# A change to a kernel

A Trainium2 kernel in Tile. Each change is traced through the code before it is run; then its result is given, and at the end why.

## The inputs

From the reference program:

~~~python
D_MODEL = 1024
BATCH = 1
SEQ = 2048
DEPTH = 1
D_INNER = 2 * D_MODEL
M_WIDTH = D_INNER // 2
M_HEADS = 4
M_DV = M_WIDTH // M_HEADS
M_DQK = M_DV // 2
M_QK = M_HEADS * M_DQK
M_CHUNK = 128
GATE_CAP = 15.0
S_WIDTH = D_INNER - M_WIDTH
S_HEADDIM = 64
S_HEADS = S_WIDTH // S_HEADDIM
S_GROUPS = 2
S_STATE = 128
S_CONV = 4
S_CHUNK = 128
S_CONV_CH = S_WIDTH + 2 * S_GROUPS * S_STATE
EPS = 1e-6
IN_SIZES = (M_QK, M_QK, M_WIDTH, M_HEADS, M_HEADS, M_WIDTH, M_WIDTH, S_WIDTH, S_CONV_CH, S_HEADS)
D_IN_PROJ = sum(IN_SIZES)
SPLIT_POINTS = tuple(int(p) for p in np.cumsum(IN_SIZES)[:-1])
kernel_name = "hymba_mlstm_ssd_parallel_heads"
_first_inputs = setup_inputs
~~~

The reference program's inputs, by name, type and shape:

~~~text
x: float32 [1, 2048, 1024]
norm_w: float32 [1, 1024]
w_in: float32 [1, 1024, 6680]
b_igate: float32 [1, 4]
b_fgate: float32 [1, 4]
conv_w: float32 [1, 1536, 4]
conv_b: float32 [1, 1536]
dt_bias: float32 [1, 16]
a_log: float32 [1, 16]
d_skip: float32 [1, 16]
mlstm_norm_w: float32 [1, 1024]
ssd_norm_w: float32 [1, 1024]
w_out: float32 [1, 2048, 1024]
final_norm_w: float32 [1024]
~~~

## The kernel

This version passes the check below.

~~~python
from contextlib import ExitStack
import concourse.bass as bass
import concourse.tile as tile
from concourse import mybir
from concourse._compat import with_exitstack
from concourse.masks import make_identity
F32 = mybir.dt.float32
F32R = mybir.dt.float32r
AF = mybir.ActivationFunctionType
ALU = mybir.AluOpType
PSUM = bass.MemoryType.PSUM
DRAM = bass.MemoryType.DRAM
P = 128
DM = 1024
KT = DM // P
SEQ = 2048
SEG = 512
NSEG = SEQ // SEG
NCH = SEG // P
NBLK = SEQ // P
MH = 4
DV = 256
SH = 16
SG = 2
HPG = SH // SG
HD = 64
GW = HPG * HD
CAP = 15.0
EPS = 1e-6
OFF_Q, OFF_K, OFF_V, OFF_I, OFF_O, OFF_ZM, OFF_ZS, OFF_X, OFF_DT = (
    0, 512, 1024, 2048, 2056, 3080, 4104, 5128, 6664)
OFF_B = OFF_X + 1024
OFF_C = OFF_B + 256
NG = 24
NEARLY = 4
NEG = -1.0e30
ONE = (DV * EPS) ** 0.5
LOG1P = [2.0 / (2 * i + 1) for i in range(8)]
PHASES = ["h0", "h1", "g0", "h2", "h3", "g1"]
def bc(ap, n):
    return ap.unsqueeze(len(ap.shape)).broadcast_to(list(ap.shape) + [n])
@with_exitstack
def hybrid_layer(ctx, tc, x, norm_w, w_in, b_igate, b_fgate, conv_w, conv_b, dt_bias,
                 a_log, d_skip, mlstm_norm_w, ssd_norm_w, w_out, final_norm_w, out):
    nc = tc.nc
    ctx.enter_context(tc.manual_schedule(engines={mybir.EngineType.PE}))
    x, out = x[0], out[0]
    w_in, w_out = w_in[0], w_out[0]
    dram = ctx.enter_context(tc.tile_pool(name="dram", bufs=1, space=DRAM))
    cst = ctx.enter_context(tc.tile_pool(name="cst", bufs=1))
    psp = ctx.enter_context(tc.tile_pool(name="psp", bufs=3, space=PSUM))
    psr = ctx.enter_context(tc.tile_pool(name="psr", bufs=5, space=PSUM))
    def pj_tile():
        return psp.tile([P, 512], F32, tag="pj", name="pj")
    def rc_tile():
        return psr.tile([P, 512], F32, tag="rc", name="rc")
    ident = cst.tile([P, P], F32, name="ident")
    make_identity(nc, ident)
    ones = cst.tile([P, P], F32, name="ones")
    nc.vector.memset(ones, 1.0)
    tri = cst.tile([P, P], F32, name="tri")
    nc.gpsimd.affine_select(out=tri, in_=ones, pattern=[[1, P]], compare_op=ALU.is_ge,
                            fill=0.0, base=0, channel_multiplier=-1)
    maskneg = cst.tile([P, P], F32, name="maskneg")
    nc.vector.tensor_scalar(maskneg, tri, -NEG, NEG, op0=ALU.mult, op1=ALU.add)
    mhalf = cst.tile([P, 1], F32, name="mhalf")
    nc.vector.memset(mhalf, -0.5)
    nwc = cst.tile([P, KT], F32, name="nwc")
    nc.sync.dma_start(nwc, norm_w[0].rearrange("(k p) -> p k", p=P))
    gbias = cst.tile([P, NG], F32, name="gbias")
    nc.sync.dma_start(gbias[:, 0:4], b_igate[0].partition_broadcast(P))
    nc.sync.dma_start(gbias[:, 4:8], b_fgate[0].partition_broadcast(P))
    nc.sync.dma_start(gbias[:, 8:24], dt_bias[0].partition_broadcast(P))
    abc = cst.tile([P, SH], F32, name="abc")
    nc.sync.dma_start(abc, a_log[0].partition_broadcast(P))
    nc.scalar.activation(abc, abc, AF.Exp)
    nc.vector.tensor_scalar_mul(abc, abc, -1.0)
    dcol = cst.tile([P, SG, HPG // 2], F32, name="dcol")
    for i in range(2):
        nc.sync.dma_start(dcol[i * HD:(i + 1) * HD],
                          d_skip[0].rearrange("(g r i) -> i g r", g=SG, i=2)[i].partition_broadcast(HD))
    rg = cst.tile([P, NBLK, SG], F32, name="rg")
    cw = cst.tile([P, 12, 4], F32, name="cw")
    nc.sync.dma_start(cw, conv_w[0].rearrange("(t p) k -> p t k", p=P))
    cb = cst.tile([P, 12], F32, name="cb")
    nc.sync.dma_start(cb, conv_b[0].rearrange("(t p) -> p t", p=P))
    nwo = cst.tile([P, 16], F32, name="nwo")
    nc.sync.dma_start(nwo[:, 0:8], mlstm_norm_w[0].rearrange("(t p) -> p t", p=P))
    nc.sync.dma_start(nwo[:, 8:16], ssd_norm_w[0].rearrange("(t p) -> p t", p=P))
    nc.vector.tensor_scalar_mul(nwo[:, 0:8], nwo[:, 0:8], float(DV) ** 0.5)
    halo = cst.tile([P, 12, 3], F32, name="halo")
    nc.vector.memset(halo, 0.0)
    mcar = cst.tile([MH, 1], F32, name="mcar")
    nc.vector.memset(mcar, 0.0)
    mixd = [[dram.tile([P, 2, SEG], F32, name=f"mixh{s}_{h}") for h in range(MH)]
            + [dram.tile([P, 4, SEG], F32, name=f"mixg{s}_{g}") for g in range(SG)]
            for s in range(NSEG)]
    mrowd = [dram.tile([2, MH, SEG], F32, name=f"mrow{s}") for s in range(NSEG)]
    arowd = [dram.tile([NCH, SH, P], F32, name=f"arow{s}") for s in range(NSEG)]
    yd = [dram.tile([P, 512], F32, name=f"yd{b}") for b in range(NEARLY)]
    w8p = ctx.enter_context(tc.tile_pool(name="w8p", bufs=12))
    rawp = ctx.enter_context(tc.tile_pool(name="rawp", bufs=3))
    def w8_tile(nm):
        return w8p.tile([P, 4, 512], F32R, tag="w8", name=nm)
    def load_block(cols):
        n = sum(c[1] for c in cols)
        hi, lo = [], []
        for hf in range(2):
            th, tl = w8_tile("whi"), w8_tile("wlo")
            for q in range(2):
                k0 = hf * 4 + q * 2
                raw = rawp.tile([P, 2, 512], F32, tag="raw", name="raw")
                o = 0
                for (c0, w) in cols:
                    nc.sync.dma_start(
                        raw[:, :, o:o + w],
                        w_in[k0 * P:(k0 + 2) * P, c0:c0 + w].rearrange("(k p) c -> p k c", p=P))
                    o += w
                nc.scalar.copy(th[:, 2 * q:2 * q + 2, :n], raw[:, :, :n])
                nc.vector.tensor_sub(tl[:, 2 * q:2 * q + 2, :n], raw[:, :, :n],
                                     th[:, 2 * q:2 * q + 2, :n].bitcast(F32))
            hi += [th[:, i, :] for i in range(4)]
            lo += [tl[:, i, :] for i in range(4)]
        return hi, lo
    work = ExitStack()
    pp = work.enter_context(tc.tile_pool(name="pp", bufs=1))
    def pt(shape, tag, bufs, nm=None, dt=F32):
        return pp.tile(shape, dt, tag=tag, name=nm or tag, bufs=bufs)
    S = {}
    clock = [0]
    due = []
    def later(n, fn):
        due.append((clock[0] + n, fn))
    def tick(n=1):
        clock[0] += n
        for t, fn in list(due):
            if t <= clock[0]:
                due.remove((t, fn))
                fn()
    def norm_chunk(s, c):
        r0 = s * SEG + c * P
        xt = rawp.tile([P, DM], F32, tag="raw", name="xt")
        nc.sync.dma_start(xt, x[r0:r0 + P, :])
        ss = pt([P, 2], "ss", 3)
        for i in range(2):
            jk = pt([P, 512], "jk", 1, dt=mybir.dt.bfloat16)
            nc.scalar.activation(jk, xt[:, i * 512:(i + 1) * 512], AF.Square,
                                 accum_out=ss[:, i:i + 1])
        rs = pt([P, 1], "rs", 3)
        nc.gpsimd.tensor_tensor(rs, ss[:, 0:1], ss[:, 1:2], op=ALU.add)
        nc.gpsimd.tensor_scalar(rs, rs, 1.0 / DM, EPS, op0=ALU.mult, op1=ALU.add)
        nc.gpsimd.tensor_tensor(rs, rs, mhalf, op=ALU.pow)
        nc.vector.tensor_scalar_mul(xt, xt, rs)
        S["x", s, c] = xt
    def norm_ahead(s, n):
        for c in range(n):
            norm_chunk(s, c)
            yield
    def prep_seg(s):
        hi = [w8_tile("hhi") for _ in range(2)]
        lo = [w8_tile("hlo") for _ in range(2)]
        S[s, "hi"] = [hi[k // 4][:, k % 4, :] for k in range(KT)]
        S[s, "lo"] = [lo[k // 4][:, k % 4, :] for k in range(KT)]
        for c in range(NCH):
            if ("x", s, c) not in S:
                norm_chunk(s, c)
            xt = S.pop(("x", s, c))
            for hf in range(2):
                ps = pj_tile()
                for i in range(4):
                    k = hf * 4 + i
                    nc.tensor.transpose(ps[:, i * P:(i + 1) * P], xt[:, k * P:(k + 1) * P], ident)
                d = slice(c * P, (c + 1) * P)
                for i in range(4):
                    k = hf * 4 + i
                    nc.scalar.activation(hi[hf][:, i, d], ps[:, i * P:(i + 1) * P], AF.Copy,
                                         scale=nwc[:, k:k + 1])
                    nc.vector.scalar_tensor_tensor(lo[hf][:, i, d], ps[:, i * P:(i + 1) * P],
                                                   nwc[:, k:k + 1], hi[hf][:, i, d].bitcast(F32),
                                                   op0=ALU.mult, op1=ALU.subtract)
            yield
    def ch_group(s, ps, W, col):
        hh, hl = S[s, "hi"], S[s, "lo"]
        whi, wlo = W
        c = slice(col, col + P)
        for k in range(KT):
            nc.tensor.matmul(ps, lhsT=whi[k][:, c], rhs=hh[k], start=(k == 0), stop=False)
            nc.tensor.matmul(ps, lhsT=whi[k][:, c], rhs=hl[k], start=False, stop=False)
            nc.tensor.matmul(ps, lhsT=wlo[k][:, c], rhs=hh[k], start=False, stop=(k == KT - 1))
            if k == KT // 2 - 1:
                yield
    def tk_group(s, ps, c, W, col, n):
        hh, hl = S[s, "hi"], S[s, "lo"]
        whi, wlo = W
        t = slice(c * P, (c + 1) * P)
        w = slice(col, col + n)
        for k in range(KT):
            nc.tensor.matmul(ps, lhsT=hh[k][:, t], rhs=whi[k][:, w], start=(k == 0), stop=False)
            nc.tensor.matmul(ps, lhsT=hh[k][:, t], rhs=wlo[k][:, w], start=False, stop=False)
            nc.tensor.matmul(ps, lhsT=hl[k][:, t], rhs=whi[k][:, w], start=False, stop=(k == KT - 1))
            if k == KT // 2 - 1 and n == 512:
                yield
    def gates(s, graw):
        y = pt([P, NCH, 20], "y", 1)
        li = pt([P, NCH, MH], "li", 1)
        th = pt([P, NCH, 8], "th", 1)
        nc.scalar.activation(th, graw[:, :, 0:8], AF.Tanh, scale=1.0 / CAP)
        nc.vector.tensor_scalar_mul(li, th[:, :, 0:4], CAP)
        nc.vector.tensor_scalar_mul(y[:, :, 0:4], th[:, :, 4:8], -CAP)
        nc.vector.tensor_copy(y[:, :, 4:20], graw[:, :, 8:24])
        yf = y.rearrange("p c n -> p (c n)")
        e = pt([P, NCH * 20], "ge", 1)
        nc.vector.scalar_tensor_tensor(e, yf, -1.0, yf, op0=ALU.mult, op1=ALU.max)
        nc.scalar.activation(e, e, AF.Exp, scale=-1.0)
        z = pt([P, NCH * 20], "gz", 1)
        nc.vector.tensor_scalar_add(z, e, 2.0)
        nc.vector.reciprocal(z, z)
        nc.vector.tensor_mul(z, z, e)
        z2 = pt([P, NCH * 20], "gz2", 1)
        nc.vector.tensor_mul(z2, z, z)
        pl = pt([P, NCH * 20], "gpl", 1)
        nc.vector.tensor_scalar_mul(pl, z2, LOG1P[7])
        for i in range(6, 0, -1):
            nc.vector.scalar_tensor_tensor(pl, pl, LOG1P[i], z2, op0=ALU.add, op1=ALU.mult)
        nc.vector.scalar_tensor_tensor(pl, pl, LOG1P[0], z, op0=ALU.add, op1=ALU.mult)
        sp = pt([P, NCH, 20], "sp", 2)
        nc.vector.scalar_tensor_tensor(sp.rearrange("p c n -> p (c n)"), yf, 0.0, pl,
                                       op0=ALU.max, op1=ALU.add)
        cs = pt([P, NCH, 20], "cs", 1)
        nc.vector.tensor_scalar_mul(cs[:, :, 0:4], sp[:, :, 0:4], -1.0)
        nc.vector.tensor_mul(cs[:, :, 4:20], sp[:, :, 4:20],
                             abc.unsqueeze(1).broadcast_to([P, NCH, SH]))
        yield
        ps = rc_tile()
        n = NCH * 20
        csf = cs.rearrange("p c n -> p (c n)")
        nc.tensor.matmul(ps[:, 0:n], lhsT=tri, rhs=csf, start=True, stop=True)
        nc.tensor.matmul(ps[:, 128:128 + n], lhsT=ones, rhs=csf, start=True, stop=True)
        cum = pt([P, NCH, 20], "cum", 2)
        nc.vector.tensor_copy(cum.rearrange("p c n -> p (c n)"), ps[:, 0:n])
        tot = pt([P, NCH, 20], "tot", 1)
        nc.vector.tensor_copy(tot.rearrange("p c n -> p (c n)"), ps[:, 128:128 + n])
        yield
        ps = rc_tile()
        for c in range(NCH):
            nc.tensor.transpose(ps[0:SH, c * P:(c + 1) * P], cum[:, c, 4:20], ident)
        aT = pt([SH, SEG], "bc", 5)
        nc.vector.tensor_copy(aT, ps[0:SH, :])
        nc.sync.dma_start(arowd[s].rearrange("c h l -> h c l"), aT.rearrange("h (c l) -> h c l", l=P))
        rows = []
        for src in (lambda c: cs[:, c, 0:4], lambda c: li[:, c, :], lambda c: cum[:, c, 0:4]):
            ps = rc_tile()
            for c in range(NCH):
                nc.tensor.transpose(ps[0:MH, c * P:(c + 1) * P], src(c), ident)
            t = pt([MH, SEG], "bc", 5)
            nc.vector.tensor_copy(t, ps[0:MH, :])
            rows.append(t)
        yield
        lfT, liT, bT = rows
        mp = pt([MH, NCH], "mp", 1)
        nc.vector.tensor_copy(mp[:, 0:1], mcar)
        nc.vector.tensor_tensor_scan(lfT, lfT, liT, mcar, op0=ALU.add, op1=ALU.max)
        mT = lfT
        nc.vector.tensor_copy(mp[:, 1:NCH], mT.rearrange("h (c l) -> h c l", l=P)[:, 0:NCH - 1, P - 1])
        nc.vector.tensor_copy(mcar, mT[:, SEG - 1:SEG])
        nc.vector.tensor_sub(bT, bT, mT)
        nc.sync.dma_start(mrowd[s][0], bT)
        nc.vector.tensor_tensor(liT.rearrange("h (c l) -> h c l", l=P),
                                bT.rearrange("h (c l) -> h c l", l=P), bc(mp, P), op=ALU.add)
        nc.scalar.activation(liT, liT, AF.Exp)
        nc.sync.dma_start(mrowd[s][1], liT)
        yield
        ps = rc_tile()
        for c in range(NCH):
            nc.tensor.transpose(ps[:, c * MH:(c + 1) * MH], mT[:, c * P:(c + 1) * P], ident[0:MH, 0:MH])
        emj = pt([P, NCH, MH], "emj", 2)
        nc.scalar.activation(emj.rearrange("p c h -> p (c h)"), ps[:, 0:NCH * MH], AF.Exp, scale=-2.0)
        nc.vector.tensor_scalar_mul(emj, emj, DV * EPS)
        u = pt([P, NCH, MH], "u", 2)
        nc.vector.tensor_sub(u, li, cum[:, :, 0:4])
        dend = pt([P, NCH, SH], "dend", 2)
        nc.vector.tensor_sub(dend, tot[:, :, 4:20], cum[:, :, 4:20])
        nc.scalar.activation(dend, dend, AF.Exp)
        nc.vector.tensor_mul(dend, dend, sp[:, :, 4:20])
        cdec = pt([P, NCH, SH], "cdec", 2)
        nc.scalar.activation(cdec, tot[:, :, 4:20], AF.Exp)
        S[s, "g"] = dict(sp=sp, cum=cum, emj=emj, u=u, dend=dend, cdec=cdec)
        yield
    def proj_head(s, h):
        qT = pt([P, SEG], "pa", 4, "qT")
        kT = pt([P, SEG], "pa", 4, "kT")
        v = pt([P, NCH, DV + 1], "p4", 6, "v")
        gt = pt([P, NCH, DV], "p4", 6, "gt")
        nc.gpsimd.memset(v[:, :, DV:DV + 1], ONE)
        S[s, h] = (qT, kT, v, gt)
        q0, v0 = (OFF_Q + h * P, P), (OFF_V + h * DV, DV)
        k0 = (OFF_K + h * P, P)
        def values(W):
            for c in range(0, NCH, 2):
                ps = pj_tile()
                for i in range(2):
                    yield from tk_group(s, ps[:, i * DV:(i + 1) * DV], c + i, W, 2 * P, DV)
                    if i == 0:
                        yield
                nc.scalar.copy(v[:, c:c + 2, 0:DV], ps.rearrange("p (a b) -> p a b", b=DV))
                yield
        def values_gates(W):
            graw = pt([P, NCH, NG], "graw", 1)
            for c in range(NCH):
                ps = pj_tile()
                n = DV + NG
                yield from tk_group(s, ps[:, 0:n], c, W, 0, n)
                nc.scalar.copy(v[:, c, 0:DV], ps[:, 0:DV])
                nc.vector.tensor_add(graw[:, c, :], ps[:, DV:n], gbias)
                if c == NCH - 1:
                    gq.append(gates(s, graw))
                yield
        def opens(W):
            for c in range(NCH):
                ps = pj_tile()
                yield from tk_group(s, ps, c, W, 0, 512)
                sg = pt([P, 512], "sg", 2)
                nc.scalar.activation(sg, ps, AF.Sigmoid)
                nc.vector.tensor_mul(gt[:, c, :], ps[:, DV:], sg[:, DV:])
                nc.gpsimd.tensor_mul(gt[:, c, :], gt[:, c, :], sg[:, 0:DV])
                yield
        def keys(W):
            for i, t in enumerate((qT, kT)):
                ps = pj_tile()
                yield from ch_group(s, ps, W, i * P)
                if i == 0:
                    nc.scalar.activation(t, ps, AF.Copy, scale=float(P) ** -0.5)
                else:
                    nc.scalar.copy(t, ps)
                yield
        ozm = [(OFF_O + h * DV, DV), (OFF_ZM + h * DV, DV)]
        if h == 0:
            yield from values_gates(load_block([v0, (OFF_I, 8), (OFF_DT, SH)]))
            yield from opens(load_block(ozm))
            yield from keys(load_block([q0, k0]))
        else:
            yield from opens(load_block(ozm))
            W = load_block([q0, k0, v0])
            yield from values(W)
            yield from keys(W)
    def proj_group(s, g):
        xs = [pt([P, 2, SEG], "p4", 6, "xs") for _ in range(2)]
        zg = [pt([P, 2, SEG], "p4", 6, "zg") for _ in range(2)]
        bT = pt([P, SEG], "pa", 4, "bT")
        cT = pt([P, SEG], "pa", 4, "cT")
        S[s, "s", g] = (xs, zg, bT, cT)
        def conv(W, jobs):
            for (i, t, dst) in jobs:
                ps = pj_tile()
                yield from ch_group(s, ps, W, i * P)
                raw = pt([P, SEG + 3], "cv", 2)
                nc.gpsimd.tensor_copy(raw[:, 0:3], halo[:, t, :])
                nc.scalar.copy(raw[:, 3:SEG + 3], ps)
                nc.gpsimd.tensor_copy(halo[:, t, :], raw[:, SEG:SEG + 3])
                nc.vector.tensor_scalar(dst, raw[:, 0:SEG], cw[:, t, 0:1], cb[:, t:t + 1],
                                        op0=ALU.mult, op1=ALU.add)
                for j in range(1, 4):
                    nc.vector.scalar_tensor_tensor(dst, raw[:, j:j + SEG], cw[:, t, j:j + 1], dst,
                                                   op0=ALU.mult, op1=ALU.add)
                sg = pt([P, 512], "sg", 2)
                nc.scalar.activation(sg, dst, AF.Sigmoid)
                nc.gpsimd.tensor_mul(dst, dst, sg)
                yield
        yield from conv(load_block([(OFF_X + g * GW, GW)]),
                        [(i, g * 4 + i, xs[i // 2][:, i % 2, :]) for i in range(4)])
        yield from conv(load_block([(OFF_B + g * P, P), (OFF_C + g * P, P)]),
                        [(0, 8 + g, bT), (1, 10 + g, cT)])
        W = load_block([(OFF_ZS + g * GW, GW)])
        for i in range(4):
            ps = pj_tile()
            yield from ch_group(s, ps, W, i * P)
            dst = zg[i // 2][:, i % 2, :]
            nc.scalar.activation(dst, ps, AF.Sigmoid)
            nc.vector.tensor_mul(dst, dst, ps)
            yield
    def rec_head(s, h):
        qT, kT, v, gt = S.pop((s, h))
        G = S[s, "g"]
        nn = DV + 1
        nm = pt([P, SEG], "bc", 5, "nm")
        nc.sync.dma_start(nm, mrowd[s][0, h].partition_broadcast(P))
        isc = pt([P, SEG], "bc", 5, "isc")
        nc.sync.dma_start(isc, mrowd[s][1, h].partition_broadcast(P))
        w = pt([P, NCH], "wt", 2)
        nc.vector.tensor_add(w, G["u"][:, :, h], nm.rearrange("p (c l) -> p c l", l=P)[:, :, P - 1])
        nc.scalar.activation(w, w, AF.Exp)
        E = pt([P, SEG], "bc", 5, "E")
        for c in range(NCH):
            d = slice(c * P, (c + 1) * P)
            nc.vector.scalar_tensor_tensor(E[:, d], nm[:, d], G["u"][:, c, h:h + 1], maskneg,
                                           op0=ALU.add, op1=ALU.min)
        nc.scalar.activation(E, E, AF.Exp)
        qp = pt([P, SEG], "t2", 7, "qp")
        nc.vector.tensor_mul(qp, qT, isc)
        L = {}
        def scores(c):
            d = slice(c * P, (c + 1) * P)
            ps = rc_tile()
            nc.tensor.matmul(ps[:, 0:P], lhsT=kT[:, d], rhs=qT[:, d], start=True, stop=True)
            nc.tensor.transpose(ps[:, P:2 * P], kT[:, d], ident)
            st = pt([P, P], "sm", 6, "st")
            nc.vector.tensor_mul(st, ps[:, 0:P], E[:, d])
            kw = pt([P, P], "sm", 6, "kw")
            nc.scalar.activation(kw, ps[:, P:2 * P], AF.Copy, scale=w[:, c:c + 1])
            L["s", c] = (st, kw)
        def memory(c):
            d = slice(c * P, (c + 1) * P)
            st, kw = L.pop(("s", c))
            C = S.get(("C", h))
            nps = rc_tile()
            nc.tensor.matmul(nps[:, 0:nn], lhsT=st, rhs=v[:, c, :], start=True, stop=C is None)
            if C is not None:
                nc.tensor.matmul(nps[:, 0:nn], lhsT=qp[:, d], rhs=C, start=False, stop=True)
            cps = rc_tile()
            nc.tensor.matmul(cps[:, 0:nn], lhsT=kw, rhs=v[:, c, :], start=True, stop=True)
            if C is None:
                C = S["C", h] = pt([P, nn], f"C{h}", 1, "C")
                nc.vector.tensor_copy(C, cps[:, 0:nn])
            else:
                nc.vector.scalar_tensor_tensor(C, C, isc[:, c * P + P - 1:c * P + P], cps[:, 0:nn],
                                               op0=ALU.mult, op1=ALU.add)
            dn = pt([P, 1], "dn", 3)
            nc.vector.tensor_copy(dn, nps[:, DV:nn])
            nc.vector.scalar_tensor_tensor(dn, dn, dn, G["emj"][:, c, h:h + 1],
                                           op0=ALU.mult, op1=ALU.max)
            jk = pt([P, 512], "jk", 1, dt=mybir.dt.bfloat16)
            sq = pt([P, 1], "sq", 3)
            nc.scalar.activation(jk[:, 0:DV], nps[:, 0:DV], AF.Square, accum_out=sq)
            nc.gpsimd.tensor_tensor(sq, dn, sq, op=ALU.add)
            nc.gpsimd.tensor_tensor(sq, sq, mhalf, op=ALU.pow)
            mx = pt([P, DV], "mx", 2)
            nc.vector.scalar_tensor_tensor(mx, nps[:, 0:DV], sq, gt[:, c, :], op0=ALU.mult, op1=ALU.mult)
            L["m", c] = mx
        def turn(c):
            mx = L.pop(("m", c))
            if c % 2 == 0:
                L["t"] = rc_tile()
            mps = L["t"]
            mv = mps.rearrange("p (a c l) -> p a c l", a=2, c=2)
            for i in range(2):
                nc.tensor.transpose(mv[:, i, c % 2, :], mx[:, i * P:(i + 1) * P], ident)
            if c % 2 == 1:
                ms = pt([P, 512], "ms", 2)
                nc.scalar.copy(ms, mps)
                nc.sync.dma_start(mixd[s][h][:, :, (c - 1) * P:(c + 1) * P],
                                  ms.rearrange("p (a t) -> p a t", a=2))
        yield
        scores(0)
        yield
        for c in range(NCH):
            memory(c)
            later(3, lambda c=c: turn(c))
            if c + 1 < NCH:
                scores(c + 1)
            yield
    def rec_group(s, g):
        xs, zg, bT, cT = S.pop((s, "s", g))
        G = S[s, "g"]
        hs = slice(g * HPG, (g + 1) * HPG)
        ws = slice(4 + g * HPG, 4 + (g + 1) * HPG)
        v3 = "p (r e) -> p r e"
        L = {}
        def decay(c):
            E = pt([P, HPG, P], "e4", 2, "E")
            nc.sync.dma_start(E, arowd[s][c, hs, :].partition_broadcast(P))
            nc.gpsimd.tensor_tensor(E, E, bc(G["cum"][:, c, ws], P), op=ALU.subtract)
            nc.vector.tensor_scalar_min(E, E, 0.0)
            nc.scalar.activation(E, E, AF.Exp)
            L["E", c] = E
            ea = pt([P, 4, P], "bc", 5, "ea")
            for i in range(2):
                nc.sync.dma_start(ea[i * HD:(i + 1) * HD],
                                  arowd[s][c, g * HPG + i:(g + 1) * HPG:2, :].partition_broadcast(HD))
            nc.scalar.activation(ea, ea, AF.Exp)
            L["ea", c] = ea
        def tokens(c):
            d = slice(c * P, (c + 1) * P)
            cps = rc_tile()
            nc.tensor.matmul(cps[:, 0:P], lhsT=bT[:, d], rhs=cT[:, d], start=True, stop=True)
            nc.tensor.transpose(cps[:, P:2 * P], bT[:, d], ident)
            xps = rc_tile()
            for i in range(4):
                nc.tensor.transpose(xps[:, i * P:(i + 1) * P], xs[i // 2][:, i % 2, d], ident)
            xdt = pt([P, GW], "t2", 7, "xdt")
            nc.vector.tensor_tensor(xdt.rearrange(v3, e=HD), xps.rearrange(v3, e=HD),
                                    bc(G["sp"][:, c, ws], HD), op=ALU.mult)
            bt = pt([P, P], "sm", 6, "bt")
            nc.scalar.copy(bt, cps[:, P:2 * P])
            cbm = pt([P, P], "sm", 6, "cbm")
            nc.vector.tensor_mul(cbm, cps[:, 0:P], tri)
            xw = pt([P, GW], "t2", 7, "xw")
            nc.vector.tensor_tensor(xw.rearrange(v3, e=HD), xps.rearrange(v3, e=HD),
                                    bc(G["dend"][:, c, hs], HD), op=ALU.mult)
            E = L["E", c]
            nc.vector.tensor_mul(E, E, cbm.unsqueeze(1).broadcast_to([P, HPG, P]))
            L["a", c] = (bt, xdt, xw)
        def states(c):
            d = slice(c * P, (c + 1) * P)
            bt, xdt, xw = L["a", c]
            ea = L.pop(("ea", c))
            t1 = pt([P, 4, P], "t2", 7, "t1")
            H = S.get(("H", g))
            if H is not None:
                ops = rc_tile()
                for i in range(4):
                    nc.tensor.matmul(ops[:, i * P:(i + 1) * P], lhsT=H[:, i * P:(i + 1) * P],
                                     rhs=cT[:, d], start=True, stop=True)
                nc.vector.tensor_mul(t1, ops.rearrange("p (a l) -> p a l", l=P), ea)
                for i in range(4):
                    nc.vector.scalar_tensor_tensor(t1[:, i, :], xs[i // 2][:, i % 2, d],
                                                   dcol[:, g, i:i + 1], t1[:, i, :],
                                                   op0=ALU.mult, op1=ALU.add)
            else:
                for i in range(4):
                    nc.vector.tensor_scalar_mul(t1[:, i, :], xs[i // 2][:, i % 2, d], dcol[:, g, i:i + 1])
            sps = rc_tile()
            nc.tensor.matmul(sps, lhsT=bt, rhs=xw, start=True, stop=True)
            if H is None:
                H = S["H", g] = pt([P, GW], f"H{g}", 1, "H")
                nc.vector.tensor_copy(H, sps)
            else:
                nc.gpsimd.tensor_tensor(H.rearrange(v3, e=HD), H.rearrange(v3, e=HD),
                                        bc(G["cdec"][:, c, hs], HD), op=ALU.mult)
                nc.vector.tensor_add(H, H, sps)
            L["t1", c] = t1
        def outs(c):
            bt, xdt, xw = L.pop(("a", c))
            E = L.pop(("E", c))
            y = L.pop(("t1", c))
            yps = rc_tile()
            for r in range(HPG):
                o = (r % 2) * HD
                nc.tensor.matmul(yps[o:o + HD, (r // 2) * P:(r // 2 + 1) * P],
                                 lhsT=xdt[:, r * HD:(r + 1) * HD], rhs=E[:, r, :],
                                 start=True, stop=True, tile_position=(0, o))
            nc.vector.tensor_add(y, yps.rearrange("p (a l) -> p a l", l=P), y)
            ms = pt([P, 4, P], "ms", 2)
            for i in range(2):
                nc.vector.tensor_mul(ms[:, 2 * i:2 * i + 2, :], y[:, 2 * i:2 * i + 2, :],
                                     zg[i][:, :, c * P:(c + 1) * P])
            nc.sync.dma_start(mixd[s][MH + g][:, :, c * P:(c + 1) * P], ms)
            nc.scalar.activation(y, ms, AF.Square)
            nc.gpsimd.tensor_add(y[:, 0:2, :], y[:, 0:2, :], y[:, 2:4, :])
            q = pt([P, P], "sm", 6, "q")
            nc.gpsimd.tensor_add(q, y[:, 0, :], y[:, 1, :])
            L["q", c] = q
        def turn(c):
            q = L.pop(("q", c))
            ps = rc_tile()
            nc.tensor.matmul(ps[:, 0:1], lhsT=q, rhs=ones[:, 0:1], start=True, stop=True)
            r = rg[:, s * NCH + c, g:g + 1]
            nc.vector.tensor_scalar(r, ps[:, 0:1], 1.0 / GW, EPS, op0=ALU.mult, op1=ALU.add)
            nc.gpsimd.tensor_tensor(r, r, mhalf, op=ALU.pow)
        decay(0)
        yield
        tokens(0)
        yield
        for c in range(NCH):
            states(c)
            if c + 1 < NCH:
                decay(c + 1)
            yield
            outs(c)
            later(5, lambda c=c: turn(c))
            if c + 1 < NCH:
                tokens(c + 1)
            yield
    def proj(s, ph):
        return proj_head(s, int(ph[1])) if ph[0] == "h" else proj_group(s, int(ph[1]))
    def rec(s, ph):
        return rec_head(s, int(ph[1])) if ph[0] == "h" else rec_group(s, int(ph[1]))
    def chain(*gs):
        for g in gs:
            yield from g
    gq = []
    def step(q):
        while q:
            try:
                next(q[0])
                return
            except StopIteration:
                q.pop(0)
    def weave(a, n, prev, nrec, hooks=(), n0=0, r0=0):
        done = 0
        for i, _ in enumerate(a):
            tick()
            if i in hooks:
                step(gq)
            if i < n0:
                want = (i + 1) * r0 // n0
            else:
                want = r0 + ((i + 1 - n0) * (nrec - r0)) // (n - n0)
            while prev is not None and done < want:
                next(prev, None)
                done += 1
        if prev is not None:
            for _ in prev:
                pass
    NSLOT = {"h": 16, "g": 20}
    NREC = {"h": 5, "g": 9}
    def mesh(a, n, b, at):
        for i, _ in enumerate(a):
            if i in at:
                next(b, None)
            yield
        for _ in b:
            pass
    for _ in prep_seg(0):
        pass
    prev, nrec = None, 0
    for s in range(NSEG):
        for ph in PHASES:
            a, n = proj(s, ph), NSLOT[ph[0]]
            hooks = (4, 7, 9, 11, 13) if ph == PHASES[0] else ()
            if ph == PHASES[-1] and s + 1 < NSEG:
                a = mesh(a, n, prep_seg(s + 1), (14, 15, 16, 18))
            weave(a, n, prev, nrec, hooks)
            while gq:
                step(gq)
            prev, nrec = rec(s, ph), NREC[ph[0]]
            next(prev)
    wo = {}
    def load_out(n, q, alloc):
        th, tl = alloc("wohi"), alloc("wolo")
        for j in range(2):
            raw = rawp.tile([P, 2, 512], F32, tag="raw", name="raw")
            k0 = q * 4 + j * 2
            nc.sync.dma_start(raw, w_out[k0 * P:(k0 + 2) * P, n * 512:(n + 1) * 512]
                              .rearrange("(k p) c -> p k c", p=P))
            for m in range(2):
                t = 2 * j + m
                sc = nwo[:, k0 + m:k0 + m + 1]
                nc.scalar.activation(th[:, t, :], raw[:, m, :], AF.Copy, scale=sc)
                nc.vector.scalar_tensor_tensor(tl[:, t, :], raw[:, m, :], sc, th[:, t, :].bitcast(F32),
                                               op0=ALU.mult, op1=ALU.subtract)
        wo[q, n] = (th, tl)
    def load_mix(b, halves, alloc):
        s, c = b // NCH, b % NCH
        d = slice(c * P, (c + 1) * P)
        mh, ml = alloc("mh"), alloc("ml")
        for i, m in enumerate(halves):
            if i == 0:
                for h in range(MH):
                    nc.sync.dma_start(m[:, 2 * h:2 * h + 2, :], mixd[s][h][:, :, d])
            else:
                for g in range(SG):
                    nc.sync.dma_start(m[:, 4 * g:4 * g + 4, :], mixd[s][MH + g][:, :, d])
            w = slice(i * 8, (i + 1) * 8)
            nc.scalar.copy(mh[:, w, :], m)
            nc.vector.tensor_sub(ml[:, w, :], m, mh[:, w, :].bitcast(F32))
        return mh, ml
    def out_half(b, n, mh, ml, xt):
        for (k0, k1, g) in ((0, 8, None), (8, 12, 0), (12, 16, 1)):
            ps = pj_tile()
            for k in range(k0, k1):
                wh, wl = (t[:, k % 4, :] for t in wo[k // 4, n])
                nc.tensor.matmul(ps, lhsT=mh[:, k, :], rhs=wh, start=(k == k0), stop=False)
                nc.tensor.matmul(ps, lhsT=mh[:, k, :], rhs=wl, start=False, stop=False)
                nc.tensor.matmul(ps, lhsT=ml[:, k, :], rhs=wh, start=False, stop=(k == k1 - 1))
            if g is None:
                nc.vector.tensor_add(xt, ps, xt)
            else:
                nc.vector.scalar_tensor_tensor(xt, ps, rg[:, b, g:g + 1], xt, op0=ALU.mult, op1=ALU.add)
            yield
    def raw_half(nm):
        return rawp.tile([P, 8, P], F32, tag="raw", name=nm)
    def w8_mix(nm):
        return w8p.tile([P, 16, P], F32R, tag="w8", name=nm)
    def early(b, alloc):
        mh, ml = load_mix(b, [raw_half("mt") for _ in range(2)], alloc)
        xt = rawp.tile([P, 512], F32, tag="raw", name="xe")
        nc.sync.dma_start(xt, x[b * P:(b + 1) * P, 0:512])
        for _ in out_half(b, 0, mh, ml, xt):
            yield
        nc.sync.dma_start(yd[b], xt)
    next(prev)
    for q in range(4):
        load_out(0, q, w8_tile)
        next(prev)
        tick(2)
    for _ in chain(early(0, w8_mix), early(1, w8_mix)):
        next(prev, None)
        tick(2)
    for _ in prev:
        tick(2)
    tick(9)
    work.close()
    fin = ctx.enter_context(tc.tile_pool(name="fin", bufs=1))
    def fw8_tile(nm):
        return fin.tile([P, 4, 512], F32R, tag="fw8", name=nm, bufs=8)
    def fin_mix(nm):
        return fin.tile([P, 16, P], F32R, tag=nm, name=nm)
    for b in range(2, NEARLY):
        for _ in early(b, w8_mix if b % 2 else fin_mix):
            pass
        for q in range(2 * b - 4, 2 * b - 2):
            load_out(1, q, fw8_tile)
    fwbc = fin.tile([P, DM], F32, name="fwbc")
    nc.sync.dma_start(fwbc, final_norm_w.partition_broadcast(P))
    for b in range(NBLK):
        xt = rawp.tile([P, DM], F32, tag="raw", name="fx")
        if b < NEARLY:
            nc.sync.dma_start(xt[:, 0:512], yd[b])
            nc.sync.dma_start(xt[:, 512:], x[b * P:(b + 1) * P, 512:])
        else:
            nc.sync.dma_start(xt, x[b * P:(b + 1) * P, :])
        mt = [fin.tile([P, 8, P], F32, tag="mt", name="mt", bufs=2) for _ in range(2)]
        mh, ml = load_mix(b, mt, w8_mix if b % 2 else fin_mix)
        sq = fin.tile([P, 2], F32, tag="fsq", name="fsq", bufs=2)
        for n in range(2):
            cs = slice(n * 512, (n + 1) * 512)
            if n == 1 or b >= NEARLY:
                for _ in out_half(b, n, mh, ml, xt[:, cs]):
                    pass
            jk = fin.tile([P, 512], mybir.dt.bfloat16, tag="fjk", name="fjk", bufs=1)
            nc.scalar.activation(jk, xt[:, cs], AF.Square, accum_out=sq[:, n:n + 1])
        rs = fin.tile([P, 1], F32, tag="frs", name="frs", bufs=2)
        nc.gpsimd.tensor_tensor(rs, sq[:, 0:1], sq[:, 1:2], op=ALU.add)
        nc.gpsimd.tensor_scalar(rs, rs, 1.0 / DM, EPS, op0=ALU.mult, op1=ALU.add)
        nc.gpsimd.tensor_tensor(rs, rs, mhalf, op=ALU.pow)
        nc.vector.scalar_tensor_tensor(xt, xt, rs, fwbc, op0=ALU.mult, op1=ALU.mult)
        nc.sync.dma_start(out[b * P:(b + 1) * P, :], xt)
_INS = ['x', 'norm_w', 'w_in', 'b_igate', 'b_fgate', 'conv_w', 'conv_b', 'dt_bias', 'a_log',
        'd_skip', 'mlstm_norm_w', 'ssd_norm_w', 'w_out', 'final_norm_w']
def kernel(**inputs):
    import numpy as np
    import concourse.bacc as bacc
    from concourse.bass_utils import run_bass_kernel_spmd
    nc = bacc.Bacc("TRN2", target_bir_lowering=False, num_devices=1)
    arrays, args = {}, []
    for name in _INS:
        a = np.ascontiguousarray(inputs[name])
        arrays[f"in_{name}"] = a
        args.append(nc.dram_tensor(f"in_{name}", a.shape, mybir.dt.from_np(a.dtype),
                                   kind="ExternalInput").ap())
    args.append(nc.dram_tensor("out_0", (1, SEQ, DM), F32, kind="ExternalOutput").ap())
    with tile.TileContext(nc) as tc:
        hybrid_layer(tc, *args)
    r = run_bass_kernel_spmd(nc, [arrays], core_ids=[0])
    return r.results[0]["out_0"]
~~~

## The check

Each version is built for the chip and then run in the instruction-level simulator with its race detector on. The run must end, and the outputs must be finite and agree with the reference within bounds. A version can fail by a data race, a semaphore race, a deadlock, NaN or inf, wrong values, a read of memory that it has not written, or a refusal by the build. The simulator fills memory that was never written with NaN and refuses most reads of bytes that still belong to an earlier tile. Tile gives a tile its slot at its first write; tiles of one tag take their slots in the order in which the code first writes them, while other ready work may be reordered; a deadlock over slots is found when the kernel is built.

## Change 1, to the kernel above

~~~diff
--- before.py
+++ after.py
@@ -66,32 +66,33 @@
     mhalf = cst.tile([P, 1], F32, name="mhalf")
     nc.vector.memset(mhalf, -0.5)
     nwc = cst.tile([P, KT], F32, name="nwc")
-    nc.sync.dma_start(nwc, norm_w[0].rearrange("(k p) -> p k", p=P))
     gbias = cst.tile([P, NG], F32, name="gbias")
-    nc.sync.dma_start(gbias[:, 0:4], b_igate[0].partition_broadcast(P))
-    nc.sync.dma_start(gbias[:, 4:8], b_fgate[0].partition_broadcast(P))
-    nc.sync.dma_start(gbias[:, 8:24], dt_bias[0].partition_broadcast(P))
     abc = cst.tile([P, SH], F32, name="abc")
-    nc.sync.dma_start(abc, a_log[0].partition_broadcast(P))
-    nc.scalar.activation(abc, abc, AF.Exp)
-    nc.vector.tensor_scalar_mul(abc, abc, -1.0)
     dcol = cst.tile([P, SG, HPG // 2], F32, name="dcol")
-    for i in range(2):
-        nc.sync.dma_start(dcol[i * HD:(i + 1) * HD],
-                          d_skip[0].rearrange("(g r i) -> i g r", g=SG, i=2)[i].partition_broadcast(HD))
     rg = cst.tile([P, NBLK, SG], F32, name="rg")
     cw = cst.tile([P, 12, 4], F32, name="cw")
-    nc.sync.dma_start(cw, conv_w[0].rearrange("(t p) k -> p t k", p=P))
     cb = cst.tile([P, 12], F32, name="cb")
-    nc.sync.dma_start(cb, conv_b[0].rearrange("(t p) -> p t", p=P))
     nwo = cst.tile([P, 16], F32, name="nwo")
-    nc.sync.dma_start(nwo[:, 0:8], mlstm_norm_w[0].rearrange("(t p) -> p t", p=P))
-    nc.sync.dma_start(nwo[:, 8:16], ssd_norm_w[0].rearrange("(t p) -> p t", p=P))
-    nc.vector.tensor_scalar_mul(nwo[:, 0:8], nwo[:, 0:8], float(DV) ** 0.5)
     halo = cst.tile([P, 12, 3], F32, name="halo")
     nc.vector.memset(halo, 0.0)
     mcar = cst.tile([MH, 1], F32, name="mcar")
     nc.vector.memset(mcar, 0.0)
+    nc.scalar.dma_start(nwc, norm_w[0].rearrange("(k p) -> p k", p=P))
+    def load_consts():
+        nc.scalar.dma_start(gbias[:, 0:4], b_igate[0].partition_broadcast(P))
+        nc.scalar.dma_start(gbias[:, 4:8], b_fgate[0].partition_broadcast(P))
+        nc.scalar.dma_start(gbias[:, 8:24], dt_bias[0].partition_broadcast(P))
+        nc.scalar.dma_start(abc, a_log[0].partition_broadcast(P))
+        nc.scalar.activation(abc, abc, AF.Exp)
+        nc.vector.tensor_scalar_mul(abc, abc, -1.0)
+        for i in range(2):
+            nc.scalar.dma_start(dcol[i * HD:(i + 1) * HD],
+                                d_skip[0].rearrange("(g r i) -> i g r", g=SG, i=2)[i].partition_broadcast(HD))
+        nc.scalar.dma_start(cw, conv_w[0].rearrange("(t p) k -> p t k", p=P))
+        nc.scalar.dma_start(cb, conv_b[0].rearrange("(t p) -> p t", p=P))
+        nc.scalar.dma_start(nwo[:, 0:8], mlstm_norm_w[0].rearrange("(t p) -> p t", p=P))
+        nc.scalar.dma_start(nwo[:, 8:16], ssd_norm_w[0].rearrange("(t p) -> p t", p=P))
+        nc.vector.tensor_scalar_mul(nwo[:, 0:8], nwo[:, 0:8], float(DV) ** 0.5)
     mixd = [[dram.tile([P, 2, SEG], F32, name=f"mixh{s}_{h}") for h in range(MH)]
             + [dram.tile([P, 4, SEG], F32, name=f"mixg{s}_{g}") for g in range(SG)]
             for s in range(NSEG)]
@@ -139,28 +140,25 @@
                 fn()
     def norm_chunk(s, c):
         r0 = s * SEG + c * P
-        xt = rawp.tile([P, DM], F32, tag="raw", name="xt")
+        xt = pt([P, DM], "p4", 6, "xt") if s == 0 else rawp.tile([P, DM], F32, tag="raw", name="xt")
         nc.sync.dma_start(xt, x[r0:r0 + P, :])
-        ss = pt([P, 2], "ss", 3)
-        for i in range(2):
-            jk = pt([P, 512], "jk", 1, dt=mybir.dt.bfloat16)
-            nc.scalar.activation(jk, xt[:, i * 512:(i + 1) * 512], AF.Square,
-                                 accum_out=ss[:, i:i + 1])
+        ss = pt([P, 1], "ss", 3)
+        jk = pt([P, DM], "jk", 1, dt=mybir.dt.bfloat16)
+        nc.scalar.activation(jk, xt, AF.Square, accum_out=ss)
         rs = pt([P, 1], "rs", 3)
-        nc.gpsimd.tensor_tensor(rs, ss[:, 0:1], ss[:, 1:2], op=ALU.add)
-        nc.gpsimd.tensor_scalar(rs, rs, 1.0 / DM, EPS, op0=ALU.mult, op1=ALU.add)
+        nc.gpsimd.tensor_scalar(rs, ss, 1.0 / DM, EPS, op0=ALU.mult, op1=ALU.add)
         nc.gpsimd.tensor_tensor(rs, rs, mhalf, op=ALU.pow)
         nc.vector.tensor_scalar_mul(xt, xt, rs)
         S["x", s, c] = xt
-    def norm_ahead(s, n):
-        for c in range(n):
-            norm_chunk(s, c)
-            yield
     def prep_seg(s):
         hi = [w8_tile("hhi") for _ in range(2)]
         lo = [w8_tile("hlo") for _ in range(2)]
         S[s, "hi"] = [hi[k // 4][:, k % 4, :] for k in range(KT)]
         S[s, "lo"] = [lo[k // 4][:, k % 4, :] for k in range(KT)]
+        if s > 0:
+            for c in range(NCH - 1):
+                norm_chunk(s, c)
+                yield
         for c in range(NCH):
             if ("x", s, c) not in S:
                 norm_chunk(s, c)
@@ -238,7 +236,7 @@
         nc.tensor.matmul(ps[:, 128:128 + n], lhsT=ones, rhs=csf, start=True, stop=True)
         cum = pt([P, NCH, 20], "cum", 2)
         nc.vector.tensor_copy(cum.rearrange("p c n -> p (c n)"), ps[:, 0:n])
-        tot = pt([P, NCH, 20], "tot", 1)
+        tot = pt([P, NCH, 20], "gpl", 1, "tot")
         nc.vector.tensor_copy(tot.rearrange("p c n -> p (c n)"), ps[:, 128:128 + n])
         yield
         ps = rc_tile()
@@ -428,7 +426,7 @@
             nc.vector.tensor_copy(dn, nps[:, DV:nn])
             nc.vector.scalar_tensor_tensor(dn, dn, dn, G["emj"][:, c, h:h + 1],
                                            op0=ALU.mult, op1=ALU.max)
-            jk = pt([P, 512], "jk", 1, dt=mybir.dt.bfloat16)
+            jk = pt([P, DM], "jk", 1, dt=mybir.dt.bfloat16)
             sq = pt([P, 1], "sq", 3)
             nc.scalar.activation(jk[:, 0:DV], nps[:, 0:DV], AF.Square, accum_out=sq)
             nc.gpsimd.tensor_tensor(sq, dn, sq, op=ALU.add)
@@ -610,25 +608,30 @@
             yield
         for _ in b:
             pass
-    for _ in prep_seg(0):
-        pass
+    for c in range(NCH):
+        norm_chunk(0, c)
+    p0 = prep_seg(0)
+    next(p0)
+    load_consts()
     prev, nrec = None, 0
     for s in range(NSEG):
         for ph in PHASES:
             a, n = proj(s, ph), NSLOT[ph[0]]
             hooks = (4, 7, 9, 11, 13) if ph == PHASES[0] else ()
+            if (s, ph) == (0, PHASES[0]):
+                a = mesh(chain((None for _ in range(1)), a), n, p0, (0, 1, 2))
             if ph == PHASES[-1] and s + 1 < NSEG:
-                a = mesh(a, n, prep_seg(s + 1), (14, 15, 16, 18))
+                a = mesh(a, n, prep_seg(s + 1), (9, 10, 11, 14, 15, 16, 18))
             weave(a, n, prev, nrec, hooks)
             while gq:
                 step(gq)
             prev, nrec = rec(s, ph), NREC[ph[0]]
             next(prev)
     wo = {}
-    def load_out(n, q, alloc):
+    def load_out(n, q, alloc, stage):
         th, tl = alloc("wohi"), alloc("wolo")
         for j in range(2):
-            raw = rawp.tile([P, 2, 512], F32, tag="raw", name="raw")
+            raw = stage()
             k0 = q * 4 + j * 2
             nc.sync.dma_start(raw, w_out[k0 * P:(k0 + 2) * P, n * 512:(n + 1) * 512]
                               .rearrange("(k p) c -> p k c", p=P))
@@ -671,19 +674,25 @@
         return rawp.tile([P, 8, P], F32, tag="raw", name=nm)
     def w8_mix(nm):
         return w8p.tile([P, 16, P], F32R, tag="w8", name=nm)
-    def early(b, alloc):
-        mh, ml = load_mix(b, [raw_half("mt") for _ in range(2)], alloc)
-        xt = rawp.tile([P, 512], F32, tag="raw", name="xe")
+    def raw_tile():
+        return rawp.tile([P, 2, 512], F32, tag="raw", name="raw")
+    def raw_x():
+        return rawp.tile([P, 512], F32, tag="raw", name="xe")
+    def work_x():
+        return pt([P, 512], "t2", 7, "xe")
+    def early(b, xtile):
+        mh, ml = load_mix(b, [raw_half("mt") for _ in range(2)], w8_mix)
+        xt = xtile()
         nc.sync.dma_start(xt, x[b * P:(b + 1) * P, 0:512])
         for _ in out_half(b, 0, mh, ml, xt):
             yield
         nc.sync.dma_start(yd[b], xt)
     next(prev)
     for q in range(4):
-        load_out(0, q, w8_tile)
+        load_out(0, q, w8_tile, raw_tile)
         next(prev)
         tick(2)
-    for _ in chain(early(0, w8_mix), early(1, w8_mix)):
+    for _ in chain(*(early(b, work_x) for b in range(3))):
         next(prev, None)
         tick(2)
     for _ in prev:
@@ -693,13 +702,12 @@
     fin = ctx.enter_context(tc.tile_pool(name="fin", bufs=1))
     def fw8_tile(nm):
         return fin.tile([P, 4, 512], F32R, tag="fw8", name=nm, bufs=8)
-    def fin_mix(nm):
-        return fin.tile([P, 16, P], F32R, tag=nm, name=nm)
-    for b in range(2, NEARLY):
-        for _ in early(b, w8_mix if b % 2 else fin_mix):
-            pass
-        for q in range(2 * b - 4, 2 * b - 2):
-            load_out(1, q, fw8_tile)
+    def fraw_tile():
+        return fin.tile([P, 2, 512], F32, tag="fraw", name="fraw", bufs=2)
+    for q in range(4):
+        load_out(1, q, fw8_tile, fraw_tile)
+    for _ in early(3, raw_x):
+        pass
     fwbc = fin.tile([P, DM], F32, name="fwbc")
     nc.sync.dma_start(fwbc, final_norm_w.partition_broadcast(P))
     for b in range(NBLK):
@@ -709,8 +717,8 @@
             nc.sync.dma_start(xt[:, 512:], x[b * P:(b + 1) * P, 512:])
         else:
             nc.sync.dma_start(xt, x[b * P:(b + 1) * P, :])
-        mt = [fin.tile([P, 8, P], F32, tag="mt", name="mt", bufs=2) for _ in range(2)]
-        mh, ml = load_mix(b, mt, w8_mix if b % 2 else fin_mix)
+        mt = [fin.tile([P, 8, P], F32, tag="mt", name="mt", bufs=4) for _ in range(2)]
+        mh, ml = load_mix(b, mt, w8_mix)
         sq = fin.tile([P, 2], F32, tag="fsq", name="fsq", bufs=2)
         for n in range(2):
             cs = slice(n * 512, (n + 1) * 512)
~~~

### Trace

1. The diff in order.
 - Constant loads move from `nc.sync` to `nc.scalar` queues. All but `nwc` move into `load_consts()`.
 - `norm_chunk`: for `s == 0`, `xt` comes from tag "p4" (6 slots), otherwise still from `raw` (`rawp`, `bufs=3`). It uses one Square over `[P, DM]`, `ss` is `[P, 1]`, and "jk" grows to 2048 B. `norm_ahead` goes.
 - `prep_seg`: for `s > 0`, three `norm_chunk` calls with a yield each come before the four transpose chunks.
 - `tot` takes tag "gpl".
 - Start-up: four `norm_chunk(0, c)`, one `next(p0)`, `load_consts()`, and the rest of `p0` meshed into h0 at (0, 1, 2).
 - The last phase of a segment meshes `prep_seg(s + 1)` at (9, 10, 11, 14, 15, 16, 18).
 - Tail: `load_out` gains `stage`, `early` gains `xtile` (tag "t2" through `work_x`), there is a new tag "fraw", `mt` goes to 4 bufs, and mixes always come from `w8`.

2. Constants. Is each one written before its first read in code order? `nwc` is loaded before `next(p0)` reads `nwc[:, k:k + 1]`. `gbias` is first read in `values_gates` and `abc` in `gates`. `cw` and `cb` are read in g0, `dcol` in `rec_group`, `nwo` in `load_out`. All follow the `load_consts()` call. A plain copy issued from ACT is HWDGE, as the Trainium skill's DMA page allows, with no cast. Written in time.

3. Start-up slots on "p4". Four `xt` (4096 B each, in slots of `[P, 4, 257]` fp32 = 4112 B) plus `v` and `gt` of h0 make 6. `v` is written by `memset(v[:, :, DV:DV + 1], ONE)`. h1 needs two more, and by then all four `xt` have been transposed during h0. It fits.

4. h0 mesh: does a matmul read a chunk before its writer is traced? `next(p0)` writes chunk 0.
 - Trip 0 is the dummy, then chunk 1.
 - Trip 1 is `tk_group` c=0 (n = 280, so no inner yield), then chunk 2.
 - Trip 2 is c=1, then chunk 3.
 - Trip 3 is c=2; trip 4 is c=3, which appends to `gq`.
 Every read follows its write. The hook at 4 steps `gq` after the append, and `while gq` drains the rest. The extra trip is harmless since `prev` is None.

5. `norm_chunk` arithmetic: `accum_out=ss` sums 1024 squares, and `rs = ss/DM + EPS` to the power `mhalf` (-0.5) gives the same value as the sum of two halves. `jk` is `[P, DM]` bf16 in both users of the tag.

6. `tot` on "gpl": `pl` is last read when `sp` is formed, before `tot` is first written. `tot` is last read for `dend` and `cdec`, before the next segment's `pl`. No cycle with one slot.

7. Last-phase mesh, g1 of segment 0. Trips of `proj_group(0, 1)`: `ch_group` yields once at `k == KT // 2 - 1` = 3, and the job yields once more, so each job takes two trips.
 - Trips 0 to 7: `load_block` X, four jobs.
 - Trips 8 to 11: `load_block` B/C at the start of 8, two jobs.
 - Trips 12 to 19: `load_block([(OFF_ZS + g * GW, GW)])` at the start of 12, four jobs. The total of 20 agrees with `NSLOT`.
 `mesh` runs `if i in at: next(b, None)` after trip i of `a`. After trips 9, 10 and 11 it therefore runs `norm_chunk(1, 0)`, `(1, 1)` and `(1, 2)`. Chunk c's transposes come after trips 14, 15 and 16; chunk 3 (norm plus transposes) comes after 18.

8. Raw slots at trip 12. With s = 1, `xt` is `rawp.tile([P, DM], F32, tag="raw", name="xt")`. The raw sequence is: four tiles of B/C (trip 8), xt0, xt1, xt2, then four tiles of ZS (trip 12). Three slots exist. Are the B/C tiles the blockers? They are released after their `scalar.copy` and `tensor_sub`, so they are not. The three `xt` then hold all three slots. An `xt` is let go only after its last reader, the `nc.tensor.transpose(ps[...], xt[...], ident)` calls after trip 14.

9. Can ZS staging get a slot otherwise? Tiles of one tag are first written in code order, so ZS raw0 cannot jump ahead of xt0 to xt2. It needs the release of xt0, which needs the transposes of trip 14. Could those transposes run before the ZS matmuls? `manual_schedule(engines={mybir.EngineType.PE})` keeps PE in the code's order, so they stand behind the matmuls of trips 12 to 14. Those matmuls read `whi` and `wlo`, which are written from ZS raw tiles. Even apart from PE order, the transposes write a `pj` tile whose first write follows the `pj` tiles of ZS trips 12 and 14. The cycle is: ZS raw0 ← release of xt0 ← transposes on PE ← ZS matmuls ← `whi` ← ZS raw0.

10. Does any loop edge relieve it? The former schedule (14, 15, 16, 18) ran `norm_chunk` only after trip 12 had claimed its four raw tiles, so no `xt` sat across a load. Now the first three are claimed before. With two held, one slot would still cycle; with three, none is left. The case arises in every segment with `s + 1 < NSEG`, first at s = 0.

11. SBUF room in the work phase, in bytes per partition: w8 98304, raw 12288, constants about 2856.
 - pp: p4 24672, pa 8192, bc 10240, t2 14336, e4 8192, sm 3072, cv 4120, sg 4096, ms 4096, C 4112, H 4096, mx 2048, jk 2048, gate tiles about 5072, small ones about 80. That is 98472.
 - The sum is about 211920 against about 212800 (about 208 KiB). Rounding small tiles to 32 B adds roughly 700 and still fits. The exact rounding is not printed.
 The fin phase has fw8 65536 + fraw 8192 + mt 16384 + fwbc 4096 + fjk 1024, less than pp.

12. Tail. `wo[*, 0]` holds 8 of 12 w8 slots, and each mix takes 2 of the other 4. `work_x` draws on `pp` before `work.close()`. `early(3, raw_x)` takes two halves and one x from three raw slots. `fraw` slots turn over within `load_out`. No cycle there.

13. Weighing. The start-up mesh, tag reuse and tail hold, and space is narrow but fits. The slot cycle of steps 7 to 9 rests on fixed code order and three slots, so it does not depend on timing. The forecast is that the build finds a deadlock over the `raw` slots in g1 of segment 0, before any value is computed.

Verdict before the run: it deadlocks (chance of passing: 4 in 100).

### Result

The version deadlocked.

~~~text
DeadlockException: Deadlock detected!
Tile E_3746 (needed by I-3747, InstDMACopy from kernel.py::468) is waiting for a slot of tag 'e4' of pool 'pp' (bufs=2); all of that tag's slots are held by E_3386, E_3568.
Tile raw_3100 (needed by I-3101, InstDMACopy from kernel.py::116) is waiting for a slot of tag 'raw' (without tag= or offset=, a tile's tag is its name) of pool 'rawp' (bufs=3); all of that tag's slots are held by xt_3009, xt_3031, xt_3066.
Tile cv_4680 (needed by I-4681, InstTensorCopy from kernel.py::355) is waiting for a slot of tag 'cv' (without tag= or offset=, a tile's tag is its name) of pool 'pp' (bufs=2); all of that tag's slots are held by cv_4596, cv_4637.
If the tiles on a line above must be live at the same time, raise bufs= for their tag or give some of them another tag.
  line 750, in kernel: with tile.TileContext(nc) as tc:
~~~

## Trying a fix

Steps 8 and 9 found this. The message's raw_3100 is the first ZS staging tile of trip 12, and its holders xt_3009, xt_3031 and xt_3066 are the norms meshed after trips 9, 10 and 11. The norms must follow that load.

~~~diff
--- before.py
+++ after.py
@@ -622,5 +622,5 @@
                 a = mesh(chain((None for _ in range(1)), a), n, p0, (0, 1, 2))
             if ph == PHASES[-1] and s + 1 < NSEG:
-                a = mesh(a, n, prep_seg(s + 1), (9, 10, 11, 14, 15, 16, 18))
+                a = mesh(a, n, prep_seg(s + 1), (12, 13, 14, 15, 16, 17, 18))
             weave(a, n, prev, nrec, hooks)
             while gq:
~~~

The four ZS raw tiles and their readers are now traced in trip 12, before xt0 takes a slot. Chunks 0 to 2 hold three slots only until their transposes after trips 15, 16 and 17; chunk 3 is normed after 18, and no other raw tile intervenes. Each slot wait then points back in code. The pj demand stays at one open tile plus two. The narrow SBUF total and the untested tail remain the risk. Chance of passing: 90 in 100.

The patched version passed the check.

The run confirms that the slot cycle is gone and that the start-up, the space and the tail hold in the simulator; the patched version was not run on a chip. The patch cures the fault. "The norms must follow that load" is too strong: by the code, two held `xt` leave one slot, through which the ZS tiles can pass in turn. In the code the patch places the early norms after trips 12 to 14, where the change had placed them after trips 9 to 11.

## Why change 1 failed

The rule that decides the case, that a tile takes its slot at its first write and that tiles of one tag are first written in code order, is the check's stated rule. That an `xt` keeps its slot until its last reader agrees with the message, and the order of events comes from the code. The `e4` and `cv` waits are likely consequences of the stalled PE. Before the change, each `norm_chunk` of the next segment ran in the same call as its transposes, from trip 14 on.

On a chip. The build stops while the instructions are being ordered, so no program exists and nothing reaches a chip.

The trace in hindsight. The forecast of a deadlock was right, and steps 7 to 9 decided it. The recount gives 20 trips for g1, 98472 bytes for `pp` and 211920 bytes in all, as stated. Step 9 took the PE order from the name `manual_schedule`, whose definition is not printed; its second argument, the `pj` first-write order, does not need that. Step 11 left the rounding open; the patched version, with the same pools, passed, so the space fits. The start-up mesh and tail of steps 4 and 12 also stand in the patched version.

To carry over. When a prefetch is moved earlier in an interleaved schedule, list the first writes of its tag in code order and check that the held tiles leave a slot for any later tile of the tag that their own release depends on.
